# A change to a kernel

A Trainium2 kernel in raw Bass. Each change is traced through the code before it is run; then its result is given, and at the end why.

## The inputs

From the reference program:

~~~python
D_MODEL = 1024
BATCH = 1
SEQ = 128
DEPTH = 2
DEC_BATCH = 1
DEC_SEQ = 512
PAST_LEN = 128
GRID_W = 64
EPS = 1e-6
Q_BLOCK = 128
DA_H = 4
DA_HD = 64
DA_W = DA_H * 2 * DA_HD
ROPE_BASE = 10000.0
SSM_H = 8
SSM_P = 64
SSM_G = 2
SSM_HG = SSM_H // SSM_G
SSM_N = 128
SSM_DI = SSM_H * SSM_P
SSM_CHUNK = 128
CONV_W = 5
CONV_CH = SSM_DI + 2 * SSM_G * SSM_N
NA_H = 8
NA_HD = 64
NA_W = NA_H * NA_HD
WIN_R = 8
WIN_C = 16
QB_C = 16
IN_SIZES = (DA_W, DA_W, DA_W, SSM_DI, CONV_CH, 2 * SSM_H, NA_W, NA_W, NA_W)
IN_W = 3 * DA_W + SSM_DI + CONV_CH + 2 * SSM_H + 3 * NA_W
N_EXPERTS = 32
TOP_K = 4
EXPERT_FF = 128
SHARED_FF = 256
ROUTE_SCALE = 2.5
kernel_name = "hybrid_diffusion_trunk_step"
~~~

The reference program's inputs, by name, type and shape:

~~~text
x_prompt: float32 [1, 128, 1024]
x_sample: float32 [1, 512, 1024]
c: float32 [1, 1024]
cache_da_k: float32 [1, 2, 4, 128, 2, 64]
cache_da_v: float32 [1, 2, 4, 128, 128]
cache_na_k: float32 [1, 2, 8, 128, 64]
cache_na_v: float32 [1, 2, 8, 128, 64]
state_ssm_f: float32 [1, 2, 8, 64, 128]
state_ssm_b: float32 [1, 2, 8, 64, 128]
c_ctx: float32 [1024]
w_ada: float32 [2, 1024, 6144]
b_ada: float32 [2, 6144]
g_pre1: float32 [2, 1024]
g_post1: float32 [2, 1024]
g_pre2: float32 [2, 1024]
g_post2: float32 [2, 1024]
w_in: float32 [2, 1024, 4624]
w_gate: float32 [2, 1024, 3072]
da_lambda: float32 [2, 4, 64]
da_subln: float32 [2, 128]
ssm_conv_w: float32 [2, 5, 1024]
ssm_conv_b: float32 [2, 1024]
ssm_dt_bias: float32 [2, 2, 8]
ssm_a_log: float32 [2, 2, 8]
ssm_d: float32 [2, 8]
ssm_norm: float32 [2, 512]
na_rpb: float32 [2, 8, 15, 31]
w_br_da: float32 [2, 512, 1024]
w_br_ssm: float32 [2, 512, 1024]
w_br_na: float32 [2, 512, 1024]
w_out: float32 [2, 1024, 1024]
w_router: float32 [2, 1024, 32]
b_router: float32 [2, 32]
w_e_gate: float32 [2, 32, 1024, 128]
w_e_up: float32 [2, 32, 1024, 128]
w_e_down: float32 [2, 32, 128, 1024]
w_s_gate: float32 [2, 1024, 256]
w_s_up: float32 [2, 1024, 256]
w_s_down: float32 [2, 256, 1024]
~~~

## The kernel

This version passes the check below. Parts that the changes do not touch are left out, as marked.

~~~python
import math
from contextlib import ExitStack
import concourse.bass as bass
import numpy as np
from concourse import mybir
F32 = mybir.dt.float32
ALU = mybir.AluOpType
ACT = mybir.ActivationFunctionType
AX = mybir.AxisListType
P = 128
D = 1024
KT = D // P
DEPTH = 2
CTX = 128
LAT = 512
TOK = CTX + LAT
TILES = TOK // P
PAST = 128
# ... lines 19 to 21 left out
DA_H, DA_HD = 4, 64
NA_H, NA_HD = 8, 64
# ... lines 24 to 26 left out
WIN_R, WIN_C, QB_C = 8, 16, 16
NBLK = GRID_W // QB_C
# ... lines 29 to 32 left out
RPB_ROW = RPB_FRONT + RPB_R * WCOLS + 32
# ... lines 34 to 66 left out
def tok(t):
    return slice(t * P, (t + 1) * P)
# ... lines 69 to 106 left out
        self.sem, self.n = sem, 0
# ... lines 108 to 113 left out
def spread(ap, axis, n):
    ap = ap.unsqueeze(axis)
    shape = list(ap.shape)
    shape[axis] = n
    return ap.broadcast_to(shape)
# ... lines 119 to 125 left out
def load_section(cx, sp, L, i, first=False):
# ... lines 127 to 143 left out
    elif kind == "br":
        src = w[{"a": "w_br_da", "s": "w_br_ssm", "n": "w_br_na"}[which]]
# ... lines 146 to 160 left out
def project_fm(cx, pe, wide, c, lat, ctx, hT=None, kt_n=KT):
# ... lines 162 to 173 left out
        self.cx, self.L, self.which, self.banks, self.fold_bank = cx, L, which, banks, fold_bank
# ... lines 175 to 271 left out
        self.bias = tile[:, 128:144].rearrange("p (i k) -> p i k", i=2)
# ... lines 273 to 284 left out
    step = cx.vlink
# ... lines 286 to 303 left out
    step = cx.vlink
# ... lines 305 to 310 left out
def stage_first(nc, cx):
    w = cx.w
    L = 0
    with ExitStack() as st:
        def sb(name, shape):
            return st.enter_context(nc.sbuf_tensor(name, shape, F32))
# ... lines 317 to 322 left out
        sem = cx.sem
        ps = cx.ps
# ... lines 325 to 369 left out
        def _(act):
# ... lines 371 to 385 left out
            for k in range(KT):
                act.wait_ge(sem("xnT_ready"), k + 1)
                act.activation(cx.hT[:, k, CTX:TOK], ps[:, k % 4, :], ACT.Identity, scale=cx.mod_scale[:, 0, k, 1:2],
                               bias=cx.mod_shift[:, 0, k, 1:2]).then_inc(sem("h_lat_ready"), 1)
# ... lines 390 to 415 left out
def stage_ssm(nc, cx, L):
    w = cx.w
    sem = cx.sem
    LE, GT, GE, LT, ONES = cx.le, cx.gt, cx.ge, cx.lt, cx.ones
    with ExitStack() as st:
        def sb(name, shape):
            return st.enter_context(nc.sbuf_tensor(f"{name}_{L}", shape, F32))
# ... lines 423 to 437 left out
        cols = sb("ssm_cols", [P, 52])
# ... lines 439 to 448 left out
        ps = cx.ps
# ... lines 450 to 674 left out
        def _(act):
# ... lines 676 to 766 left out
            def squares(t):
                act.wait_ge(sem("y_done"), t + 1)
                if t >= 2:
                    act.wait_ge(sem("y_squares"), 2 * (t - 1))
                for g in range(SSM_G):
                    act.activation(xdd[:, t % 2, g * 256:(g + 1) * 256], xs[:, t, g * 256:(g + 1) * 256],
                                   ACT.Square, accum_out=st2[:, 0, 2 * t + g:2 * t + g + 1]).then_inc(
                        sem("y_squares"), 1)
            for t in range(TILES):
                for d in range(2):
# ... lines 777 to 780 left out
                    act.activation(mt[:, n % 3, :, :].rearrange("p h s -> p (h s)"),
                                   ps[:, 1:3, :].rearrange("p b s -> p (b s)"), ACT.Exp).then_inc(sem("seg_exp"), 1)
# ... lines 783 to 792 left out
            act.activation(st2[:, 1, :], st2[:, 0, :], ACT.Sqrt, scale=1.0 / 256, bias=cx.eps[:, :]).then_inc(
                sem("y_rms"), 1)
            for m in range(4):
                act.wait_ge(sem("ossm_turned"), m + 1)
                act.activation(cx.oT[:, m, CTX:TOK], ps[:, m % 2, :], ACT.Copy, scale=nrm[:, m:m + 1]).then_inc(
                    sem("ossm_lat"), 1)
        @block.gpsimd
        def _(pool):
# ... lines 801 to 821 left out
            for t in range(TILES):
# ... lines 823 to 830 left out
                pool.tensor_tensor(by_head(y), by_head(y), spread(hb[:, 2, 0:8], 2, SSM_P), ALU.mult).then_inc(
# ... lines 832 to 834 left out
        def _(dve):
# ... lines 836 to 841 left out
            dve.tensor_copy(cols[:, :], ps[:, 7, 0:52]).then_inc(sem("cols_ready"), 1)
# ... lines 843 to 864 left out
            dve.tensor_tensor(dv[:, 0], ps[:, 6, 0:80].rearrange("p (t h) -> p t h", h=16),
                              spread(hb[:, 0, :], 1, TILES), ALU.add).then_inc(sem("dt_read"), 1)
# ... lines 867 to 885 left out
            dve.tensor_tensor(a, dv[:, 3], spread(hb[:, 1, :], 1, TILES), ALU.mult).then_inc(sem("a_ready"), 1)
# ... lines 887 to 912 left out
            for t in range(TILES):
# ... lines 914 to 921 left out
                for d in range(2):
# ... lines 923 to 925 left out
                    dve.tensor_tensor(m4, m4, spread(cbm[:, d, :, :], 2, 4), ALU.mult).then_inc(sem("mt_ready"), 1)
# ... lines 927 to 945 left out
            for m in range(4):
                dve.wait_ge(sem("ossm_turned"), m + 1)
                dve.tensor_scalar(cx.oT[:, m, 0:CTX], ps[:, 2 + m % 2, 0:P], nrm[:, m:m + 1], None, ALU.mult).then_inc(
                    sem("ossm_ctx"), 1)
def stage_mix_s(nc, cx, L):
    sem = cx.sem
    ps = cx.ps
    with ExitStack() as st:
# ... lines 954 to 958 left out
        def _(pe):
            wide = section_ready(cx, pe, ("br", "s")).rearrange("p (k n) -> p k n", k=4)
            for m in range(KT):
# ... lines 962 to 964 left out
                project_fm(cx, pe, wide, slice(m * P, (m + 1) * P), ps[:, b, :], ps[:, b + 1, 0:P], cx.oT, 4).then_inc(
# ... lines 966 to 978 left out
HALF = TOK // 2
KH = KT // 2
def stage_mix(nc, cx, L, n, branch, g0):
    sem = cx.sem
    ps = cx.ps
# ... lines 984 to 986 left out
    first, second = slice(0, HALF), slice(HALF, TOK)
    with ExitStack() as st:
        def sb(name, shape):
            return st.enter_context(nc.sbuf_tensor(f"{name}{n}_{L}", shape, F32))
# ... lines 991 to 993 left out
        S = sb("mix_S", [P, 2, 4, KH, P])
        part = sb("mix_part", [P, 3, HALF])
        u2, u3, u4 = part[:, 0, :], part[:, 1, :], part[:, 2, :]
# ... lines 997 to 1003 left out
        def weights(eng, q):
            wide = section_ready(cx, eng, ("gate", g0 + q // 2)).rearrange("p (k n) -> p k n", k=KT)
            a = slice((q % 2) * 2 * P, (q % 2) * 2 * P + P)
            b = slice((q % 2) * 2 * P + P, (q % 2) * 2 * P + 2 * P)
# ... lines 1008 to 1025 left out
        def _(pe):
# ... lines 1027 to 1056 left out
            def branches(q):
# ... lines 1058 to 1060 left out
                for c in range(2):
                    for x, half in enumerate((first, second)):
                        for k in range(4):
                            ins = pe.matmul(ps[:, BR + 2 * c + x, 0:HALF], wb[:, k, (2 * q + c) * P:(2 * q + c + 1) * P],
                                            cx.oT[:, k, half], start=(k == 0), stop=(k == 3))
# ... lines 1066 to 1076 left out
        def _(act):
            for q in range(PAIRS):
                b = q % 2
                act.wait_ge(name("c11"), q + 1)
                act.activation(gate[:, b, 0, first], gate[:, b, 0, first], ACT.Tanh, scale=0.5)
                act.wait_ge(name("c22"), q + 1)
                act.activation(gate[:, b, 1, second], gate[:, b, 1, second], ACT.Tanh, scale=0.5)
                act.wait_ge(name("c21"), q + 1)
                act.activation(gate[:, b, 1, first], gate[:, b, 1, first], ACT.Tanh, scale=0.5)
                act.wait_ge(name("c12"), q + 1)
                act.activation(gate[:, b, 0, second], gate[:, b, 0, second], ACT.Tanh, scale=0.5).then_inc(
# ... lines 1088 to 1128 left out
                                      ALU.add).then_inc(name("gated"), 1)
            gates(0)
            for q in range(1, PAIRS):
                merge(q - 1)
                gates(q)
            merge(PAIRS - 1)
def stage_da(nc, cx, L):
    w = cx.w
# ... lines 1137 to 1143 stand in the diff
        qT = sb("da_qT", [P, DA_H, TOK])
        kT = sb("da_kT", [P, DA_H, KW])
        v = sb("da_v", [P, TILES + 1, 512])
        stage = sb("da_stage", [P, DA_H, P])
        rope = sb("da_rope", [P, 2, LAT])
        rt = sb("da_rt", [P, 2, LAT])
        e = sb("da_e", [P, 2, 2, PAST + LAT])
        aT = sb("da_aT", [P, 5, P])
        o = sb("da_o", [P, TILES, 512])
        sub = sb("da_sub", [P, P])
        lam = sb("da_lam", [P, 4, DA_HD])
        lk = sb("da_lk", [P, 2])
        ls = sb("da_ls", [P, 8])
        nmx = sb("da_nmx", [P, 2, 2])
        sm = sb("da_sm", [P, 2, 2])
# ... lines 1159 to 1164 stand in the diff
        else:
            ada = NoJob()
        block = st.enter_context(nc.Block())
        @block.sync
        def _(sp):
            sp.dma_start(stage[:, :, :], w["cache_da_k"].rearrange("o l h n t d -> (o l) h n (t d)")[
                bass.ds(L, 1)].rearrange("o h n d -> n (o h) d")).then_inc(sem("da_cache_k"), 16)
            sp.dma_start(v[:, 1, :].rearrange("p (h d) -> p h d", h=DA_H),
# ... lines 1173 to 1175 left out
            sp.dma_start(sub[:, :], w["da_subln"][bass.ds(L, 1)].broadcast_to([P, P])).then_inc(sem("da_small"), 16)
            sp.dma_start(lam[:, :, :].rearrange("p a b -> p (a b)"),
                         w["da_lambda"].rearrange("l a b -> l (a b)")[bass.ds(L, 1)].broadcast_to(
                             [P, 4 * DA_HD])).then_inc(sem("da_small"), 16)
# ... lines 1180 to 1182 left out
            sp.wait_ge(sem("da_k_staged"), 1)
            sp.dma_start(cx.new_da_k.rearrange("o l h n t d -> (o l) h n (t d)")[bass.ds(L, 1)].rearrange(
                "o h n d -> n (o h) d"), stage[:, :, :]).then_inc(sem("da_stored"), 16)
            sp.wait_ge(sem("da_v_out"), 1)
            sp.dma_start(cx.new_da_v.rearrange("o l h n d -> (o l) h n d")[bass.ds(L, 1)].rearrange(
                "o h n d -> n (o h) d"), v[:, 0, :].rearrange("p (h d) -> p h d", h=DA_H)).then_inc(
# ... lines 1189 to 1193 left out
        def _(pe):
            for n in range(8):
                q, m = n < 4, n % 4
                wide = section_ready(cx, pe, ("in", "dq" if q else "dk")).rearrange("p (k n) -> p k n", k=KT)
                if n >= 2:
                    pe.wait_ge(sem("da_lat_out"), n - 1)
                    pe.wait_ge(sem("da_ctx_out"), n - 1)
                c = slice(m * P, (m + 1) * P)
                project_fm(cx, pe, wide, c, ps[:, n % 2, :], ps[:, 2 + n % 2, 0:P]).then_inc(sem("da_mm"), 1)
                if m == 3:
                    pe.wait_ge(sem("da_mm"), n + 1)
                    pe.sem_inc(cx.ring_free, 1)
                if n >= 2:
                    src = (qT if n - 2 < 4 else kT)[:, (n - 2) % 4, -LAT:]
                    if n >= 4:
                        pe.wait_ge(sem("da_sin"), n - 3)
                    pe.matmul(ps[:, 4 + n % 2, :], cx.rot, src, start=True, stop=True).then_inc(sem("da_rot"), 1)
# ... lines 1211 to 1216 stand in the diff
                if t >= 2:
                    pe.wait_ge(sem("da_v_out"), t - 1)
                if t == 1:
                    ada.folded(pe, 2)
                project_tm(cx, pe, wide, t, ps[:, 6 + t % 2, :]).then_inc(sem("da_v_mm"), 1)
                if t == 0:
                    ada.folded(pe, 1)
                    ada.fold(pe, 7)
                if t < 2:
                    n = 8 + t
                    pe.wait_ge(sem("da_lat_out"), n - 1)
# ... lines 1228 to 1246 stand in the diff
                t, h = units[u]
                if u:
                    pe.wait_ge(sem("da_exp"), 2 * u - 1)
# ... lines 1250 to 1269 stand in the diff
                pe.transpose(ps[:, 7, 0:P], e[:, u % 2, 0, 0:P], cx.ident).then_inc(sem("da_turned"), 1)
# ... lines 1271 to 1280 stand in the diff
            for u in range(len(units)):
                if u + 1 < len(units):
                    scores(u + 1)
                if u:
# ... lines 1285 to 1299 stand in the diff
            for n in range(8):
                act.wait_ge(sem("da_mm"), n + 1)
                dst = qT if n < 4 else kT
                act.activation(dst[:, n % 4, -LAT:], ps[:, n % 2, :], ACT.Copy,
                               scale=DA_HD ** -0.5 if n < 4 else 1.0).then_inc(sem("da_lat_out"), 1)
                if n == 7:
                    ada.take_fold(act, 6)
                ada.take(act, n)
            ada.take_fold(act, 7)
            ada.settle(act)
# ... lines 1310 to 1369 stand in the diff
            def rope_chunk(n):
                x = (qT if n < 4 else kT)[:, n % 4, -LAT:]
                dve.wait_ge(sem("da_rot"), n + 1)
                r = rt[:, n % 2, :]
                dve.tensor_tensor(r, ps[:, 4 + n % 2, :], rope[:, 1, :], ALU.mult).then_inc(sem("da_sin"), 1)
                step(dve, dve.tensor_tensor(x, x, rope[:, 0, :], ALU.mult))
                dve.tensor_tensor(x, x, r, ALU.add).then_inc(sem("da_roped"), 1)
            dve.wait_ge(sem("da_small"), 64)
            step(dve, dve.tensor_tensor(lam[:, 0:4:2, :], lam[:, 0:4:2, :], lam[:, 1:4:2, :], ALU.mult))
            dve.tensor_reduce(ls[:, 0:2], lam[:, 0:4:2, :], AX.X, ALU.add).then_inc(sem("da_lam_sums"), 1)
            for n in range(8):
                dve.wait_ge(sem("da_mm"), n + 1)
                dve.tensor_scalar((qT if n < 4 else kT)[:, n % 4, 0:CTX], ps[:, 2 + n % 2, 0:P],
                                  DA_HD ** -0.5 if n < 4 else 1.0, None, ALU.mult).then_inc(sem("da_ctx_out"), 1)
# ... lines 1384 to 1390 stand in the diff
            step(dve, dve.tensor_scalar(sub[:, :], sub[:, :], lk[:, 1:2], None, ALU.mult))
# ... lines 1392 to 1411 stand in the diff
                                         op1=ALU.add).then_inc(sem("da_a_ready"), 1)
            def take(u):
                t, h = units[u]
# ... lines 1415 to 1442 stand in the diff
    ps = cx.ps
    KW = TOK + PAST
    ALLK = NKEY + PAST
    units = [(b, h) for b in range(1 + NBLK) for h in range(NA_H)]
    with ExitStack() as st:
        def sb(name, shape):
            return st.enter_context(nc.sbuf_tensor(f"{name}_{L}", shape, F32))
        qT = sb("na_qT", [P, 4, TOK])
        kT = sb("na_kT", [P, 4, KW])
# ... lines 1452 to 1456 left out
        bias = sb("na_bias", [P, 2, ALLK])
# ... lines 1458 to 1460 left out
        stage = sb("na_stage", [P, NA_H, NA_HD])
        mx = sb("na_mx", [P, 4])
        nmx = sb("na_nmx", [P, 4])
# ... lines 1464 to 1474 left out
        def _(sp):
            def load_raw(n):
                b, h = units[NA_H + n]
                at = h * RPB_ROW + RPB_FRONT + col0(b - 1) - QB_C * (b - 1)
                src = bass.AP(tensor=cx.rpb_scratch.tensor, offset=L * (NA_H * RPB_ROW) + at,
                              ap=[[WCOLS, ROWS], [1, QB_C], [1, NKEY]])
                sp.dma_start(raw[:, n % 4, :], src).then_inc(sem(f"na_raw{n % 4}"), 16)
            for n in range(4):
                load_raw(n)
            sp.dma_start(stage[:, :, :], w["cache_na_k"].rearrange("o l h n d -> (o l) h n d")[
# ... lines 1485 to 1490 left out
            for t in range(1, TILES):
                sp.wait_ge(sem("na_v_out"), t + 1)
                sp.dma_start(cx.v_scratch[tok(t - 1), :], vlo[:, t - 1, :]).then_inc(sem("na_v_dumped"), 16)
# ... lines 1494 to 1501 left out
            sp.dma_start(cx.new_na_k.rearrange("o l h n d -> (o l) h n d")[bass.ds(L, 1)].rearrange(
                "o h n d -> n (o h) d"), stage[:, :, :]).then_inc(sem("na_stored"), 16)
# ... lines 1504 to 1511 left out
        def _(pe):
# ... lines 1513 to 1519 left out
            for n in range(8):
# ... lines 1521 to 1525 left out
                c = slice(m * P, (m + 1) * P)
# ... lines 1527 to 1537 left out
            for c in range(4):
                ins = pe.transpose(ps[:, 0, c * P:(c + 1) * P],
                                   stage[:, 2 * c:2 * c + 2, :].rearrange("p h d -> p (h d)"), cx.ident)
            ins.then_inc(sem("na_kc_turned"), 1)
            for c in range(4):
                ins = pe.transpose(ps[:, 1, c * P:(c + 1) * P], kT[:, c, 0:CTX], cx.ident)
# ... lines 1544 to 1548 left out
            def scores(g):
                b, h = units[2 * g]
                if g >= 2:
                    if units[2 * g - 4][0] == 0:
# ... lines 1553 to 1556 left out
                q = [qT[64 * x:64 * x + 64, c, tok(b)] for x in range(2)]
                k = [kT[64 * x:64 * x + 64, c, :] for x in range(2)]
# ... lines 1559 to 1563 left out
                else:
                    j = b - 1
                    for x in range(2):
                        pe.matmul(out[x][:, 0:NKEY], q[x],
                                  grid(k[x][:, CTX + PAST:KW])[:, :, col0(j):col0(j) + WCOLS], start=True, stop=True)
                    for x in range(2):
                        pe.matmul(out[x][:, NKEY:ALLK], q[x], k[x][:, CTX:CTX + PAST], start=True,
                                  stop=True).then_inc(sem("na_scores"), 1)
            def turn(u):
# ... lines 1573 to 1575 left out
                for c in range(1 if units[u][0] == 0 else 3):
                    ins = pe.transpose(ps[:, 4 + u % 2, c * P:(c + 1) * P], pr[:, u % 2, c * P:(c + 1) * P], cx.ident)
                ins.then_inc(sem("na_turned"), 1)
            def values(u):
                b, h = units[u]
# ... lines 1581 to 1584 left out
                c = slice(h * 64, (h + 1) * 64)
# ... lines 1586 to 1615 left out
        def _(act):
            ada.load(act, 0)
            for t in range(TILES):
                act.wait_ge(sem("na_v_mm"), t + 1)
                dst = v0[:, 0, :] if t == 0 else vlo[:, t - 1, :]
                act.activation(dst, ps[:, 6 + t % 2, :], ACT.Copy).then_inc(sem("na_v_out"), 1)
            for n in range(8):
                act.wait_ge(sem("na_mm"), n + 1)
                if n < 4:
                    act.activation(reverse(qT[:, n, CTX:TOK].rearrange("p (j r c) -> p r j c", j=NBLK, r=ROWS), 1, 3),
                                   ps[:, n % 2, :].rearrange("p (r j c) -> p r j c", j=NBLK, r=ROWS), ACT.Copy,
                                   scale=NA_HD ** -0.5).then_inc(sem("na_lat_out"), 1)
                else:
                    act.activation(kT[:, n - 4, -LAT:], ps[:, n % 2, :], ACT.Copy).then_inc(sem("na_lat_out"), 1)
# ... lines 1630 to 1635 left out
            act.activation(kT[:, :, CTX:CTX + PAST], ps[:, 0, :].rearrange("p (h n) -> p h n", h=4),
                           ACT.Copy).then_inc(sem("na_kc_out"), 1)
            def evacuate(u):
# ... lines 1639 to 1642 left out
                act.activation(pT[:, u % 2, 0:c, :].rearrange("p c q -> p (c q)"), ps[:, 4 + u % 2, 0:c * P],
                               ACT.Copy).then_inc(sem("na_pT_out"), 1)
            for u, (b, h) in enumerate(units):
# ... lines 1646 to 1648 left out
                if b == 0:
                    act.activation(pr[:, u % 2, 0:CTX], ps[:, u % 4, 0:CTX], ACT.Exp, bias=nmx[:, u % 4:u % 4 + 1],
                                   accum_out=sm[:, b % 2, h:h + 1]).then_inc(sem("na_exp"), 1)
                else:
                    if h == 0 and b >= 2:
                        act.wait_ge(sem("na_o_out"), b - 1)
                    act.activation(pr[:, u % 2, :], pr[:, u % 2, :], ACT.Exp, bias=nmx[:, u % 4:u % 4 + 1],
                                   accum_out=sm[:, b % 2, h:h + 1]).then_inc(sem("na_exp"), 1)
# ... lines 1657 to 1660 left out
        def _(dve):
# ... lines 1662 to 1670 left out
            dve.tensor_copy(stage[:, :, :].rearrange("p h d -> p (h d)"), ps[:, 1, :]).then_inc(
                sem("na_k_staged"), 1)
            dve.wait_ge(sem("na_mask"), 16)
            def maxima(u):
                b, h = units[u]
                dve.wait_ge(sem("na_scores"), u + 1)
                if u >= 4:
                    dve.wait_ge(sem("na_exp"), u - 3)
                if b == 0:
                    dve.tensor_reduce(nmx[:, u % 4:u % 4 + 1], ps[:, u % 4, 0:CTX], AX.X, ALU.max,
                                      negate=True).then_inc(sem("na_max"), 1)
                    return
                n = u - NA_H
                dve.wait_ge(sem(f"na_raw{n % 4}"), 16 * (n // 4 + 1))
                dve.tensor_tensor(bias[:, u % 2, 0:NKEY], raw[:, n % 4, :], mask[:, b - 1, :], ALU.add).then_inc(
                    sem("na_bias_ready"), 1)
                dve.wait_ge(sem("na_bias_ready"), n + 1)
                if u >= 2:
                    dve.wait_ge(sem("na_turned"), u - 1)
                dve.tensor_tensor_reduce(out=pr[:, u % 2, :], in0=ps[:, u % 4, 0:ALLK], in1=bias[:, u % 2, :],
                                         scale=1.0, scalar=-3.0e38, op0=ALU.add, op1=ALU.max,
                                         accum_out=mx[:, u % 4:u % 4 + 1]).then_inc(sem("na_s_read"), 1)
                dve.wait_ge(sem("na_s_read"), n + 1)
                dve.tensor_scalar(nmx[:, u % 4:u % 4 + 1], mx[:, u % 4:u % 4 + 1], -1.0, None, ALU.mult).then_inc(
                    sem("na_max"), 1)
            def take(b):
# ... lines 1697 to 1701 left out
                dve.tensor_tensor(o[:, b % 2, :].rearrange("p (h d) -> p h d", h=NA_H),
                                  ps[:, 6, :].rearrange("p (h d) -> p h d", h=NA_H),
                                  spread(rc[:, b % 2, :], 2, NA_HD), ALU.mult).then_inc(sem("na_o_out"), 1)
            def spill(b):
                dve.wait_ge(sem("ona_turned"), b + 1)
                src = ps[:, 7, :].rearrange("p (c q) -> p c q", c=4)
                for c in range(4):
                    if b == 0:
                        dst, s = cx.oT[:, c, 0:CTX], src[:, c, :]
                    else:
                        dst = grid(cx.oT[:, c, CTX:TOK])[:, :, QB_C * (b - 1):QB_C * b]
# ... lines 1713 to 1723 left out
            dve.wait_ge(sem("na_o_mm"), len(units))
            dve.wait_ge(sem("na_exp"), len(units))
            take(NBLK)
            spill(NBLK)
def stage_tail(nc, cx, L, m, x):
    w = cx.w
    sem = cx.sem
    ps = cx.ps
    with ExitStack() as st:
        def sb(name, shape, dt=F32):
            return st.enter_context(nc.sbuf_tensor(f"{name}_{L}", shape, dt))
# ... lines 1735 to 2023 left out
        def _(act):
# ... lines 2025 to 2027 left out
            def modulate(t):
# ... lines 2029 to 2031 left out
                for k in range(4):
                    g = min(t, 1)
                    ins = act.activation(cx.hT[:, k, tok(t)], ps[:, 4, k * P:(k + 1) * P], ACT.Identity,
                                         scale=cx.mod_scale[:, 1, k, g:g + 1], bias=cx.mod_shift[:, 1, k, g:g + 1])
                ins.then_inc(sem("h_low"), 1)
            for t in range(TILES):
# ... lines 2038 to 2041 left out
                act.activation(xn[:, t, :].rearrange("p (b n) -> p b n", b=2), ps[:, b:b + 2, :], ACT.Square,
                               accum_out=ms[:, 0, t:t + 1]).then_inc(sem("mixed_sq"), 1)
                act.wait_ge(sem("mixed_sq"), t + 1)
                act.activation(ms[:, 1, t:t + 1], ms[:, 0, t:t + 1], ACT.Sqrt, scale=1.0 / D,
                               bias=cx.eps4[:, :]).then_inc(sem("mixed_rms"), 1)
# ... lines 2047 to 2054 left out
                act.activation(ms[:, 4, t:t + 1], ms[:, 3, t:t + 1], ACT.Sqrt, scale=1.0 / D,
                               bias=cx.eps[:, :]).then_inc(sem("n2_rms"), 1)
# ... lines 2057 to 2266 left out
def stage_combine(nc, cx, L, m, x):
    sem = cx.sem
    ps = cx.ps
    BUFS = 8
    more = L + 1 < DEPTH
    with ExitStack() as st:
        def sb(name, shape):
            return st.enter_context(nc.sbuf_tensor(f"{name}_{L}", shape, F32))
# ... lines 2275 to 2312 left out
        def _(act):
            def norm(t):
                act.wait_ge(sem("x2_ready"), t + 1)
                act.activation(junk[:, t, :], x[:, t, :], ACT.Square, accum_out=fs[:, 3, t:t + 1]).then_inc(
                    sem("n1_sq"), 1)
                act.wait_ge(sem("n1_sq"), t + 1)
                act.activation(fs[:, 4, t:t + 1], fs[:, 3, t:t + 1], ACT.Sqrt, scale=1.0 / D,
                               bias=cx.eps[:, :]).then_inc(sem("n1_rms"), 1)
                act.wait_ge(sem("n1_rstd"), t + 1)
                act.activation(xn[:, t, :], x[:, t, :], ACT.Copy, scale=fs[:, 5, t:t + 1]).then_inc(sem("n1_ready"), 1)
                act.wait_ge(sem("n1_turned"), t + 1)
                g = min(t, 1)
                for k in range(KT):
                    ins = act.activation(cx.hT[:, k, tok(t)], ps[:, 6 + k // 4, (k % 4) * P:(k % 4 + 1) * P],
                                         ACT.Identity, scale=cx.mod_scale[:, 0, k, g:g + 1],
                                         bias=cx.mod_shift[:, 0, k, g:g + 1])
                ins.then_inc(sem("n1_mod"), 1)
            for t in range(TILES):
# ... lines 2331 to 2334 left out
                act.activation(fs[:, 1, t:t + 1], fs[:, 0, t:t + 1], ACT.Sqrt, scale=1.0 / D,
                               bias=cx.eps[:, :]).then_inc(sem("co_rms"), 1)
# ... lines 2337 to 2341 left out
        def _(sp):
# ... lines 2343 to 2353 left out
            for t in range(TILES):
# ... lines 2355 to 2357 left out
                dst = cx.y_prompt[0] if t == 0 else cx.y_sample[0, tok(t - 1), :]
# ... lines 2359 to 2361 left out
        def _(dve):
# ... lines 2363 to 2378 left out
            def norm(t):
                dve.wait_ge(sem("n1_rms"), t + 1)
                dve.reciprocal(fs[:, 5, t:t + 1], fs[:, 4, t:t + 1]).then_inc(sem("n1_rstd"), 1)
# ... lines 2382 to 2410 left out
def trunk(nc, w, outs):
    cx = Cx()
    cx.layer = 0
    cx.w = w
    (cx.y_prompt, cx.y_sample, cx.new_da_k, cx.new_da_v, cx.new_na_k, cx.new_na_v, cx.new_ssm_f,
     cx.new_ssm_b) = outs
    cx.v_scratch = nc.dram_tensor("v_scratch", [LAT, 512], F32, kind="Internal").ap()
    cx.h_rows = nc.dram_tensor("h_rows", [TOK, D], F32, kind="Internal").ap()
    cx.y_rows = nc.dram_tensor("y_rows", [TOP_K * TOK + 4, D], F32, kind="Internal").ap()
    cx.gate_rows = nc.dram_tensor("gate_rows", [DEPTH, 2, 2, D], F32, kind="Internal").ap()
    cx.mod_parts = nc.dram_tensor("mod_parts", [DEPTH, 4, 8, D], F32, kind="Internal").ap()
    cx.rpb_scratch = nc.dram_tensor("rpb_scratch", [DEPTH * NA_H, RPB_ROW], F32, kind="Internal").ap()
    with ExitStack() as st:
        def sb(name, shape):
            return st.enter_context(nc.sbuf_tensor(name, shape, F32))
        base = sb("base", [P, 7 * P])
        cx.fold = sb("fold", [P, 32])
        cx.eps = sb("eps", [P, 1])
        cx.eps4 = sb("eps4", [P, 1])
        cx.ring = sb("ring", [P, SLOTS, 4096])
        cx.hT = sb("hT", [P, KT, TOK])
        cx.mod_scale = sb("mod_scale", [P, 2, KT, 2])
        cx.mod_shift = sb("mod_shift", [P, 2, KT, 2])
        cx.csT = sb("csT", [P, KT, 32])
        cx.ps = st.enter_context(nc.psum_tensor("ps", [P, 8, 512], F32))
        cx.ident, cx.rot, cx.le, cx.gt, cx.ge, cx.lt, cx.ones = (base[:, n * P:(n + 1) * P] for n in range(7))
        half_sems = {}
        def sem(name):
            if name not in half_sems:
                half_sems[name] = cx.half.enter_context(nc.semaphore(f"{name}_{cx.layer}"))
            return half_sems[name]
        cx.lay = []
# ... lines 2443 to 2454 left out
        cx.sem = sem
# ... lines 2456 to 2536 left out
~~~

## The check

Each version is built for the chip and then run in the instruction-level simulator with its race detector on. The run must end, and the outputs must be finite and agree with the reference within bounds. A version can fail by a data race, a semaphore race, a deadlock, NaN or inf, wrong values, a read of memory that it has not written, or a refusal by the build. The simulator fills memory that was never written with NaN and refuses most reads of bytes that still belong to an earlier tile.

## Change 1, to the kernel above

~~~diff
--- before.py
+++ after.py
@@ -1137,7 +1137,7 @@
     sem = cx.sem
     ps = cx.ps
     KW = TOK + PAST
-    units = [(t, h) for t in range(TILES) for h in range(DA_H)]
+    units = [(t, h) for t in range(1, TILES) for h in range(DA_H)]
     with ExitStack() as st:
         def sb(name, shape):
             return st.enter_context(nc.sbuf_tensor(f"{name}_{L}", shape, F32))
@@ -1159,6 +1159,10 @@
         rc = sb("da_rc", [P, 2, 2])
         co = sb("da_co", [P, 2])
         ss = sb("da_ss", [P, 3, 20])
+        cst = sb("da_cst", [P, 7, DA_H])
+        cnm, csm, crc, cco = cst[:, 0:2, :], cst[:, 2:4, :], cst[:, 4:6, :], cst[:, 6, :]
+        ce = e[:, 0, :, 0:DA_H * P].rearrange("p m (h k) -> p m h k", h=DA_H)
+        caT = aT[:, 0:DA_H, :]
         if L + 1 < DEPTH:
             ada = AdaJob(cx, "ada_d", L + 1, (0, 1, 2, 3, 6, 7, 4, 5), (6,), 7, sb("da_ada_w", [P, KT * SEC]),
                          cx.late[:, 0:2, 0:SEC], cx.late[0:2, 2, 0:SEC])
@@ -1211,6 +1215,38 @@
                 if n == 7:
                     ada.fold(pe, 6)
                 ada.products(pe, n)
+            def turn_caches():
+                pe.wait_ge(sem("da_cache_k"), 16)
+                pe.wait_ge(sem("da_ctx_out"), 8)
+                pe.wait_ge(sem("da_lat_out"), 8)
+                for h in range(DA_H):
+                    ins = pe.transpose(ps[:, 2, h * P:(h + 1) * P], stage[:, h, :], cx.ident)
+                ins.then_inc(sem("da_kc_turned"), 1)
+                for h in range(DA_H):
+                    ins = pe.transpose(ps[:, 3, h * P:(h + 1) * P], kT[:, h, 0:CTX], cx.ident)
+                ins.then_inc(sem("da_kc_turned"), 1)
+            def ctx_scores():
+                for h in range(DA_H):
+                    for m in range(2):
+                        part = slice(64 * m, 64 * m + 64)
+                        ins = pe.matmul(ps[:, m, h * P:(h + 1) * P], qT[part, h, 0:CTX], kT[part, h, 0:CTX], start=True,
+                                        stop=True)
+                        if h == DA_H - 1:
+                            ins.then_inc(sem("da_c_scores"), 1)
+            def ctx_turn():
+                pe.wait_ge(sem("da_c_ready"), 1)
+                pe.wait_ge(sem("da_kc_out"), 1)
+                for h in range(DA_H):
+                    ins = pe.transpose(ps[:, 2, h * P:(h + 1) * P], ce[:, 0, h, :], cx.ident)
+                ins.then_inc(sem("da_c_turned"), 1)
+            def ctx_values():
+                pe.wait_ge(sem("da_c_aT"), 1)
+                pe.wait_ge(sem("da_k_staged"), 1)
+                pe.wait_ge(sem("da_v_out"), 1)
+                for h in range(DA_H):
+                    ins = pe.matmul(ps[:, 3, h * P:(h + 1) * P], caT[:, h, :], v[:, 0, h * P:(h + 1) * P], start=True,
+                                    stop=True)
+                ins.then_inc(sem("da_c_mm"), 1)
             ada.taken(pe, 8)
             wide = section_ready(cx, pe, ("in", "dv")).rearrange("p (k n) -> p k n", k=KT)
             for t in range(TILES):
@@ -1228,19 +1264,17 @@
                     pe.wait_ge(sem("da_sin"), n - 3)
                     pe.matmul(ps[:, 4 + n % 2, :], cx.rot, kT[:, n - 6, -LAT:], start=True, stop=True).then_inc(
                         sem("da_rot"), 1)
+                if t == 0:
+                    turn_caches()
+                    ctx_scores()
+                if t == 2:
+                    ctx_turn()
+                if t == 3:
+                    ctx_values()
             pe.wait_ge(sem("da_v_mm"), TILES)
             pe.sem_inc(cx.ring_free, 1)
-            pe.wait_ge(sem("da_cache_k"), 16)
-            pe.wait_ge(sem("da_ctx_out"), 8)
-            pe.wait_ge(sem("da_lat_out"), 8)
-            for h in range(DA_H):
-                ins = pe.transpose(ps[:, 0, h * P:(h + 1) * P], stage[:, h, :], cx.ident)
-            ins.then_inc(sem("da_kc_turned"), 1)
-            for h in range(DA_H):
-                ins = pe.transpose(ps[:, 1, h * P:(h + 1) * P], kT[:, h, 0:CTX], cx.ident)
-            ins.then_inc(sem("da_kc_turned"), 1)
+            pe.wait_ge(sem("da_c_exp"), 2 * DA_H)
             pe.wait_ge(sem("da_kc_out"), 1)
-            pe.wait_ge(sem("da_k_staged"), 1)
             pe.wait_ge(sem("da_roped"), 8)
             pe.wait_ge(sem("da_v_out"), TILES)
             def scores(u):
@@ -1250,20 +1284,16 @@
                 q = [qT[64 * m:64 * m + 64, h, tok(t)] for m in range(2)]
                 k = [kT[64 * m:64 * m + 64, h, :] for m in range(2)]
                 b = [s_banks(2 * u + m) for m in range(2)]
-                if t == 0:
-                    for m in range(2):
-                        pe.matmul(ps[:, b[m], 0:CTX], q[m], k[m][:, 0:CTX], start=True, stop=True).then_inc(
-                            sem("da_scores"), 1)
-                else:
-                    for m in range(2):
-                        pe.matmul(ps[:, b[m], 0:320], q[m], k[m][:, CTX:CTX + 320], start=True, stop=True)
-                    for m in range(2):
-                        pe.matmul(ps[:, b[m] + 1, 0:320], q[m], k[m][:, CTX + 320:CTX + 640], start=True,
-                                  stop=True).then_inc(sem("da_scores"), 1)
+                if u == 1:
+                    pe.wait_ge(sem("da_c_taken"), 1)
+                for m in range(2):
+                    pe.matmul(ps[:, b[m], 0:320], q[m], k[m][:, CTX:CTX + 320], start=True, stop=True)
+                for m in range(2):
+                    pe.matmul(ps[:, b[m] + 1, 0:320], q[m], k[m][:, CTX + 320:CTX + 640], start=True,
+                              stop=True).then_inc(sem("da_scores"), 1)
             def turn(u):
                 pe.wait_ge(sem("da_a_ready"), u + 1)
-                keys = 1 if units[u][0] == 0 else 5
-                for c in range(1, keys):
+                for c in range(1, 5):
                     pe.transpose(ps[:, 6, (c - 1) * P:c * P], e[:, u % 2, 0, c * P:(c + 1) * P], cx.ident)
                 if u:
                     pe.wait_ge(sem("da_o_out"), u)
@@ -1271,10 +1301,9 @@
             def values(u):
                 t, h = units[u]
                 pe.wait_ge(sem("da_aT_out"), u + 1)
-                keys = 1 if t == 0 else 5
-                for c in range(keys):
-                    ins = pe.matmul(ps[:, 7, 256:384], aT[:, c, :], v[:, c + (t > 0), h * P:(h + 1) * P],
-                                    start=(c == 0), stop=(c == keys - 1))
+                for c in range(5):
+                    ins = pe.matmul(ps[:, 7, 256:384], aT[:, c, :], v[:, c + 1, h * P:(h + 1) * P], start=(c == 0),
+                                    stop=(c == 4))
                 ins.then_inc(sem("da_o_mm"), 1)
             pe.wait_ge(sem("da_cache_v"), 16)
             scores(0)
@@ -1285,15 +1314,17 @@
                     values(u - 1)
                 turn(u)
             values(len(units) - 1)
+            def turn_out(h, t):
+                out = ps[:, 4 + h // 2, (h % 2) * P:(h % 2 + 1) * P] if t == 0 else ps[:, h, tok(t - 1)]
+                return pe.transpose(out, o[:, t, h * P:(h + 1) * P], cx.ident)
+            pe.wait_ge(sem("da_exp"), 2 * len(units))
             pe.wait_ge(sem("da_normed"), 1)
             for h in range(DA_H):
-                if h >= 2:
-                    pe.wait_ge(sem("oda_lat"), h - 1)
-                    pe.wait_ge(sem("oda_ctx"), h - 1)
-                for t in range(TILES):
-                    out = ps[:, 2 + h % 2, 0:P] if t == 0 else ps[:, h % 2, tok(t - 1)]
-                    ins = pe.transpose(out, o[:, t, h * P:(h + 1) * P], cx.ident)
-                ins.then_inc(sem("oda_turned"), 1)
+                for t in range(TILES - 1):
+                    turn_out(h, t)
+            pe.wait_ge(sem("da_normed"), 2)
+            for h in range(DA_H):
+                turn_out(h, TILES - 1).then_inc(sem("oda_turned"), 1)
         @block.scalar
         def _(act):
             ada.load(act, 0)
@@ -1310,60 +1341,77 @@
             act.wait_ge(sem("da_small"), 64)
             act.wait_ge(sem("da_lam_sums"), 1)
             act.activation(ls[:, 2:4], ls[:, 0:2], ACT.Exp).then_inc(sem("da_lam_exp"), 1)
-            for t in range(TILES):
+            def v_out(t):
                 act.wait_ge(sem("da_v_mm"), t + 1)
                 act.activation(v[:, t if t == 0 else t + 1, :], ps[:, 6 + t % 2, :], ACT.Copy).then_inc(
                     sem("da_v_out"), 1)
-            act.wait_ge(sem("da_kc_turned"), 2)
-            act.activation(kT[:, :, CTX:CTX + PAST], ps[:, 0, :].rearrange("p (h n) -> p h n", h=DA_H),
+            v_out(0)
+            act.wait_ge(sem("da_kc_turned"), 1)
+            act.activation(kT[:, :, CTX:CTX + PAST], ps[:, 2, :].rearrange("p (h n) -> p h n", h=DA_H),
                            ACT.Copy).then_inc(sem("da_kc_out"), 1)
+            for m in range(2):
+                act.wait_ge(sem("da_c_max"), m + 1)
+                for h in range(DA_H):
+                    act.activation(ce[:, m, h, :], ps[:, m, h * P:(h + 1) * P], ACT.Exp, bias=cnm[:, m, h:h + 1],
+                                   accum_out=csm[:, m, h:h + 1]).then_inc(sem("da_c_exp"), 1)
+            v_out(1)
+            v_out(2)
+            act.wait_ge(sem("da_c_turned"), 1)
+            act.activation(caT.rearrange("p h q -> p (h q)"), ps[:, 2, :], ACT.Copy).then_inc(sem("da_c_aT"), 1)
+            v_out(3)
+            v_out(4)
             def evacuate(u):
                 act.wait_ge(sem("da_turned"), u + 1)
                 if u:
                     act.wait_ge(sem("da_o_mm"), u)
-                if units[u][0]:
-                    act.activation(aT[:, 1:5, :].rearrange("p c q -> p (c q)"), ps[:, 6, :], ACT.Copy)
+                else:
+                    act.wait_ge(sem("da_c_mm"), 1)
+                act.activation(aT[:, 1:5, :].rearrange("p c q -> p (c q)"), ps[:, 6, :], ACT.Copy)
                 act.activation(aT[:, 0, :], ps[:, 7, 0:P], ACT.Copy).then_inc(sem("da_aT_out"), 1)
             def exps(u, m):
-                t = units[u][0]
                 n = 2 * u + m
                 if u >= 2:
                     act.wait_ge(sem("da_turned"), u - 1)
+                else:
+                    act.wait_ge(sem("da_c_turned"), 1)
                 act.wait_ge(sem("da_max"), n + 1)
                 b = s_banks(n)
-                if t == 0:
-                    src, dst = ps[:, b, 0:CTX], e[:, u % 2, m, 0:CTX]
-                else:
-                    src = ps[:, b:b + 2, 0:320]
-                    dst = e[:, u % 2, m, :].rearrange("p (x k) -> p x k", x=2)
+                src = ps[:, b:b + 2, 0:320]
+                dst = e[:, u % 2, m, :].rearrange("p (x k) -> p x k", x=2)
                 act.activation(dst, src, ACT.Exp, bias=nmx[:, u % 2, m:m + 1],
                                accum_out=sm[:, u % 2, m:m + 1]).then_inc(sem("da_exp"), 1)
             def squares(t):
-                act.wait_ge(sem("da_o_out"), (t + 1) * DA_H)
-                if t == 0:
+                if t:
+                    act.wait_ge(sem("da_o_out"), t * DA_H)
+                    act.wait_ge(sem("da_squares"), t * DA_H)
+                else:
+                    act.wait_ge(sem("da_c_taken"), 1)
                     act.wait_ge(sem("da_roped"), 8)
-                else:
-                    act.wait_ge(sem("da_squares"), t * DA_H)
                 for h in range(DA_H):
                     act.activation(rt[:, 0, h * P:(h + 1) * P], o[:, t, h * P:(h + 1) * P], ACT.Square,
                                    accum_out=ss[:, 0, t * DA_H + h:t * DA_H + h + 1]).then_inc(sem("da_squares"), 1)
+            def root(a, b):
+                act.wait_ge(sem("da_squares"), b * DA_H)
+                act.activation(ss[:, 1, a * DA_H:b * DA_H], ss[:, 0, a * DA_H:b * DA_H], ACT.Sqrt,
+                               scale=1.0 / (2 * DA_HD), bias=cx.eps[:, :]).then_inc(sem("da_rms"), 1)
             exps(0, 0)
             exps(0, 1)
             for u in range(len(units)):
                 if u + 1 < len(units):
                     exps(u + 1, 0)
+                    exps(u + 1, 1)
+                else:
+                    root(0, TILES - 1)
                 evacuate(u)
-                if u + 1 < len(units):
-                    exps(u + 1, 1)
+                if u == 2:
+                    squares(0)
                 if u % DA_H == 1 and u > DA_H:
-                    squares(u // DA_H - 1)
+                    squares(u // DA_H)
             squares(TILES - 1)
-            act.wait_ge(sem("da_squares"), 20)
-            act.activation(ss[:, 1, :], ss[:, 0, :], ACT.Sqrt, scale=1.0 / (2 * DA_HD), bias=cx.eps[:, :]).then_inc(
-                sem("da_rms"), 1)
+            root(TILES - 1, TILES)
             for h in range(DA_H):
                 act.wait_ge(sem("oda_turned"), h + 1)
-                act.activation(cx.oT[:, h, CTX:TOK], ps[:, h % 2, :], ACT.Copy).then_inc(sem("oda_lat"), 1)
+                act.activation(cx.oT[:, h, CTX:TOK], ps[:, h, :], ACT.Copy).then_inc(sem("oda_lat"), 1)
         @block.vector
         def _(dve):
             step = cx.vlink
@@ -1384,7 +1432,10 @@
                 if n >= 2:
                     rope_chunk(n - 2)
             rope_chunk(6)
-            rope_chunk(7)
+            for m in range(2):
+                dve.wait_ge(sem("da_c_scores"), m + 1)
+                dve.tensor_reduce(cnm[:, m, :], ps[:, m, :].rearrange("p (h k) -> p h k", h=DA_H), AX.X, ALU.max,
+                                  negate=True).then_inc(sem("da_c_max"), 1)
             dve.wait_ge(sem("da_lam_exp"), 1)
             step(dve, dve.tensor_tensor(ls[:, 4:5], ls[:, 3:4], ls[:, 2:3], ALU.subtract))
             step(dve, dve.tensor_tensor(ls[:, 5:6], ls[:, 4:5], lk[:, 0:1], ALU.subtract))
@@ -1392,20 +1443,32 @@
             dve.wait_ge(sem("da_kc_turned"), 2)
             dve.tensor_copy(stage[:, :, :].rearrange("p h d -> p (h d)"), ps[:, 1, :]).then_inc(
                 sem("da_k_staged"), 1)
+            rope_chunk(7)
+            dve.wait_ge(sem("da_c_exp"), 2 * DA_H)
+            step(dve, dve.reciprocal(crc, csm))
+            step(dve, dve.tensor_tensor(cco, csm[:, 0, :], crc[:, 1, :], ALU.mult))
+            step(dve, dve.tensor_scalar(cco, cco, ls[:, 5:6], None, ALU.mult))
+            for h in range(DA_H):
+                ins = dve.scalar_tensor_tensor(out=ce[:, 0, h, :], in0=ce[:, 1, h, :], scalar=cco[:, h:h + 1],
+                                               in1=ce[:, 0, h, :], op0=ALU.mult, op1=ALU.add)
+            ins.then_inc(sem("da_c_ready"), 1)
+            dve.wait_ge(sem("da_c_mm"), 1)
+            dve.tensor_tensor(o[:, 0, :].rearrange("p (h d) -> p h d", h=DA_H),
+                              ps[:, 3, :].rearrange("p (h d) -> p h d", h=DA_H), spread(crc[:, 0, :], 2, P),
+                              ALU.mult).then_inc(sem("da_c_taken"), 1)
             def maxima(u, m):
                 n = 2 * u + m
                 dve.wait_ge(sem("da_scores"), n + 1)
                 b = s_banks(n)
                 if n >= 4:
                     dve.wait_ge(sem("da_exp"), n - 3)
-                src = ps[:, b, 0:CTX] if units[u][0] == 0 else ps[:, b:b + 2, 0:320]
-                dve.tensor_reduce(nmx[:, u % 2, m:m + 1], src, AX.X if units[u][0] == 0 else AX.XY, ALU.max,
-                                  negate=True).then_inc(sem("da_max"), 1)
+                dve.tensor_reduce(nmx[:, u % 2, m:m + 1], ps[:, b:b + 2, 0:320], AX.XY, ALU.max, negate=True).then_inc(sem("da_max"), 1)
             def combine(u):
-                keys = CTX if units[u][0] == 0 else PAST + LAT
                 dve.wait_ge(sem("da_exp"), 2 * u + 2)
+                if u >= 2:
+                    dve.wait_ge(sem("da_o_out"), u - 1)
                 step(dve, dve.reciprocal(rc[:, u % 2, :], sm[:, u % 2, :]))
-                e0, e1 = e[:, u % 2, 0, 0:keys], e[:, u % 2, 1, 0:keys]
+                e0, e1 = e[:, u % 2, 0, :], e[:, u % 2, 1, :]
                 step(dve, dve.tensor_scalar(co[:, u % 2:u % 2 + 1], sm[:, u % 2, 0:1], rc[:, u % 2, 1:2], ls[:, 5:6],
                                             ALU.mult, ALU.mult))
                 dve.scalar_tensor_tensor(out=e0, in0=e1, scalar=co[:, u % 2:u % 2 + 1], in1=e0, op0=ALU.mult,
@@ -1415,28 +1478,31 @@
                 dve.wait_ge(sem("da_o_mm"), u + 1)
                 dve.tensor_scalar(o[:, t, h * P:(h + 1) * P], ps[:, 7, 256:384], rc[:, u % 2, 0:1], None,
                                   ALU.mult).then_inc(sem("da_o_out"), 1)
+            def norm(tiles, n):
+                cols = slice(DA_H * tiles[0], DA_H * (tiles[-1] + 1))
+                dve.wait_ge(sem("da_rms"), n)
+                step(dve, dve.reciprocal(ss[:, 2, cols], ss[:, 1, cols]))
+                for t in tiles:
+                    for h in range(DA_H):
+                        x = o[:, t, h * P:(h + 1) * P]
+                        ins = dve.scalar_tensor_tensor(out=x, in0=x, scalar=ss[:, 2, t * 4 + h:t * 4 + h + 1],
+                                                       in1=sub[:, :], op0=ALU.mult, op1=ALU.mult)
+                ins.then_inc(sem("da_normed"), 1)
             maxima(0, 0)
             maxima(0, 1)
             for u in range(len(units)):
+                combine(u)
                 if u + 1 < len(units):
                     maxima(u + 1, 0)
-                combine(u)
+                    maxima(u + 1, 1)
                 if u:
                     take(u - 1)
-                if u + 1 < len(units):
-                    maxima(u + 1, 1)
+            norm(range(TILES - 1), 1)
             take(len(units) - 1)
-            dve.wait_ge(sem("da_rms"), 1)
-            step(dve, dve.reciprocal(ss[:, 2, :], ss[:, 1, :]))
-            for t in range(TILES):
-                for h in range(DA_H):
-                    x = o[:, t, h * P:(h + 1) * P]
-                    ins = dve.scalar_tensor_tensor(out=x, in0=x, scalar=ss[:, 2, t * 4 + h:t * 4 + h + 1],
-                                                   in1=sub[:, :], op0=ALU.mult, op1=ALU.mult)
-            ins.then_inc(sem("da_normed"), 1)
+            norm(range(TILES - 1, TILES), 2)
             for h in range(DA_H):
                 dve.wait_ge(sem("oda_turned"), h + 1)
-                dve.tensor_copy(cx.oT[:, h, 0:CTX], ps[:, 2 + h % 2, 0:P]).then_inc(sem("oda_ctx"), 1)
+                dve.tensor_copy(cx.oT[:, h, 0:CTX], ps[:, 4 + h // 2, (h % 2) * P:(h % 2 + 1) * P]).then_inc(sem("oda_ctx"), 1)
 def stage_na(nc, cx, L):
     w = cx.w
     sem = cx.sem
~~~

### Trace

1. Hunks in order.
- `units` drops tile 0: 16 units instead of 20.
- New SBUF `cst` [P,7,4], split into `cnm`, `csm`, `crc`, `cco`; `ce` aliases `e[:,0]`; `caT` aliases `aT[:,0:4]`.
- PE gains `turn_caches` (banks 2 and 3), `ctx_scores` (banks 0 and 1), `ctx_turn` (bank 2) and `ctx_values` (bank 3).
- These are called after v trips 0, 0, 2 and 3. The old cache transposes (banks 0 and 1) go, and the `da_k_staged` wait moves into `ctx_values`.
- `scores`, `turn` and `values` lose the tile 0 arms; `scores(1)` waits on `da_c_taken`.
- Output turns use banks 0-3 (latent) and 4-5 (context), gated by `da_normed` 1 and 2.
- ACT: `v_out` split up, cache copy from bank 2, context exps, `caT` copy, new `squares` and `root` order.
- DVE: context maxima, `rope_chunk(7)` later, context combine and take, `norm` in two parts, `oT` copy from banks 4-5.

2. New storage. `cst` is 28 fp32, 112 bytes per partition. `ce` takes 512 of the 640 columns of each `e[:,0,m]`; `caT` takes 4 of 5 slots. The shapes fit, and the growth is small.

3. PE trip t=0. `v` goes to bank 6, and the rotation with n=8 goes to bank 4 after `da_sin` >= 5. `turn_caches` waits for `da_ctx_out` 8 (banks 2, 3 read out, context `qT`/`kT` written) and `da_lat_out` 8 (banks 0, 1 read out). It writes the four `stage` transposes to bank 2 (`da_kc_turned` 1) and the four `kT[:, h, 0:CTX]` transposes to bank 3 (`da_kc_turned` 2). `ctx_scores` then fills bank 0 with m=0 and bank 1 with m=1, each 4 x 128 = 512 columns. The eighth matmul's increment gives `da_c_scores` 2.

4. Who reads each of these banks?
- Bank 2: ACT, `ps[:, 2, :]` into `kT[:, :, CTX:CTX + PAST]` after `da_kc_turned` 1. It matches.
- Banks 0 and 1: DVE maxima after `da_c_scores` m+1, then ACT exps after `da_c_max` m+1. They match.
- Bank 3, the turned context keys: the DVE line after `dve.wait_ge(sem("da_kc_turned"), 2)` is still `dve.tensor_copy(stage[:, :, :].rearrange("p h d -> p (h d)"), ps[:, 1, :])`. That is bank 1, where the old transposes went.

5. What does bank 1 hold at that point? DVE has passed `da_c_scores` 2 two operations earlier in its stream, so `ctx_scores` has finished and bank 1 holds q.k for m=1, heads 0 to 3. The next writer of bank 1 can only be `scores`, after `da_v_mm` 5 and behind `ctx_values`, which waits on `da_k_staged` 1. So on every schedule the copy reads finite scores, indexed [query, h, key].

6. Does `stage` reach an output? SP waits on `da_k_staged` 1 and sends `stage` to `cx.new_da_k` rows L. No later printed write fixes `stage`. The output `new_da_k` therefore carries scaled scores in place of keys, in both layers. No other printed line reads bank 3 before `ctx_values` overwrites it.

7. Does the misplaced read also race? After `da_c_max` 2, ACT reads bank 1 for four exps while DVE does the small `ls` steps and then this copy of bank 1. Nothing orders the two reads. The Trainium skill's PSUM page says that two engines reading one bank and quadrant at once also collide. Whether the check's detector counts a pair of reads is not shown; no bytes are written by either side. It remains a second candidate.

8. Context chain for deadlock. ACT: `v_out(0)`, kT copy, 8 exps, `v_out(1)`, `v_out(2)`, `caT`, `v_out(3)`, `v_out(4)`. PE t=2 needs `da_v_out` 1, and `ctx_turn` needs `da_c_ready`. DVE reaches that after `rope_chunk(7)`, which needs `da_rot` 8, given by PE in t=1. PE t=3 needs `da_v_out` 2, given after the exps. `ctx_values` needs `da_c_aT`, given before `v_out(3)`. `ctx_values` gives `da_c_mm`, so DVE can do `da_c_taken`. There is no cycle.

9. Aliases. `exps(0, m)` overwrites `e[:,0]` after `da_c_turned` 1, which follows `da_c_ready` and so the DVE reads of `ce[:, 1]`. `evacuate(0)` overwrites `aT` after `da_c_mm` 1. Both are closed. `cco` and `crc` are chained by `step`; `csm` is covered by `da_c_exp` 8.

10. Bank 3 again: `ctx_values` output is read by DVE before `da_c_taken`, yet on PE only `scores(1)` waits for that. Does `scores(0)` touch bank 3? It uses `s_banks(0)` and `s_banks(1)`, whose definition is left out. If n=1 maps to bank 2, this is a race; if it maps to bank 4, the wait at u=1 suffices. The printed lines do not decide it.

11. Unit loop, middle trip u=5. PE: `scores(6)` needs `da_exp` 11, `values(4)` needs `da_aT_out` 5, `turn(5)` needs `da_a_ready` 6 and `da_o_out` 5. DVE: `combine(5)` needs `da_exp` 12 and `da_o_out` 4, which protects `rc[:,1]`; then the maxima for n=12, 13, then `take(4)`. ACT: `exps(6, m)` need `da_turned` 5, then `evacuate(5)`, then `squares(1)` on `da_o_out` 4. All are met in order.

12. End. `squares` 0-3 run at u=2, 5, 9, 13, giving `da_squares` 16 for `root(0, 4)` at u=15. `norm` on tiles 0-3 waits on `da_rms` 1, `take(15)` follows, then `squares(4)` on `da_o_out` 16 and `root(4, 5)` give `da_rms` 2. PE transposes wait on `da_exp` 32, so banks 0-5 are free. Context turns land in banks 4 and 5, which DVE reads under `oda_turned`; ACT reads bank h. They agree.

13. Weighing. The copy from bank 1 is certain on every schedule: `new_da_k` receives finite m=1 scores instead of keys. The pair of reads on bank 1 and the unseen `s_banks` mapping could show up as a race first, but neither is established. The forecast is that the run ends and `new_da_k` disagrees with the reference.

Verdict before the run: it gives wrong values (chance of passing: 3 in 100).

### Result

The version failed with a data race.

~~~text
PsumBankConflict: PSUM bank conflict (core 0): DVE READ(ps) and the earlier Activation READ(ps) both use PSUM bank 1, partitions 0-31, and nothing orders them: the earlier instruction is Activation instruction #177 and engine DVE is only synchronized with Activation instructions through #169.
Prior Instruction I-2712 : ACT Activation out=[dt.float32@da_e_0_set+768:[[2560, 128], [1, 128]], dt.float32@da_cst_0_set+13:[[28, 128], [1, 1]]] in=[dt.float32@ps_set+640:[[4096, 128], [1, 128]], dt.float32@da_cst_0_set+5:[[28, 128], [1, 1]], 1, 0] func=ActivationFunctionType.Exp  update:S[da_c_exp_0]++1
Current Instruction I-2996 : DVE TensorCopy wait:S[da_kc_turned_0]>=2 out=[dt.float32@da_stage_0_set:[[512, 128], [1, 512]]] in=[dt.float32@ps_set+512:[[4096, 128], [1, 512]]]  update:S[da_k_staged_0]++1
~~~

## Trying a fix

Steps 4 and 7 found it: I-2996, the DVE TensorCopy from ps+512 waiting for `da_kc_turned` 2, still reads bank 1 against Exp I-2712 at ps+640. The repair must supply bank 3, where `turn_caches` puts the context keys; an added wait would still stage scores.

~~~diff
--- before.py
+++ after.py
@@ -1442,5 +1442,5 @@
             step(dve, dve.tensor_scalar(sub[:, :], sub[:, :], lk[:, 1:2], None, ALU.mult))
             dve.wait_ge(sem("da_kc_turned"), 2)
-            dve.tensor_copy(stage[:, :, :].rearrange("p h d -> p (h d)"), ps[:, 1, :]).then_inc(
+            dve.tensor_copy(stage[:, :, :].rearrange("p h d -> p (h d)"), ps[:, 3, :]).then_inc(
                 sem("da_k_staged"), 1)
             rope_chunk(7)
~~~

The copy now reads the bank that `da_kc_turned` 2 orders, ACT keeps bank 1 to itself, and `ctx_values` cannot overwrite bank 3 before `da_k_staged` 1. No count changes. The remaining risk is the left-out `s_banks`: if `scores(0)` writes bank 3, it races with the DVE read before `da_c_taken`, for which on PE only `scores(1)` waits. That placement likely reflects a mapping that leaves bank 3 to unit 1, so a pass is expected. Chance of passing: 88 in 100.

The patched version failed with a data race.

~~~text
PsumBankConflict: PSUM bank conflict (core 0): PE WRITE(ps) and the earlier DVE READ(ps) both use PSUM bank 3, partitions 0-31, and nothing orders them: the earlier instruction is DVE instruction #233 and engine PE is only synchronized with DVE instructions through #232. Two engines may not access one 2048-byte PSUM bank within the same 32-partition quadrant at the same time, reads included and whether or not their bytes overlap (here partitions 0-127 on DVE and 0-127 on PE): the bank is one single-ported RAM per partition and the hardware does not arbitrate. On trn2 the NEFF runs to completion and NRT reports TRAINIUM_NC_ERROR_TYPE_PSUM_COLLISION (NRT_EXEC_COMPLETED_WITH_ERR, code 1004), a colliding read can return corrupted data and a colliding Activation or DVE write is mostly dropped; measured for every pairing of a PE write, an Activation read or write and a DVE read or write in one block, clean across quadrants and across banks. Order the two with a semaphore wait, or put them on different banks. (neuron-cc's scheduler fences such pairs, in a pass concourse does not run; Tile s
~~~

### A second try, on top of the first

The first fault is gone; another that it hid now shows, which step 10 left open. A PE write of bank 3 is unordered after DVE #233, with PE synchronized through #232; the text is cut before its instruction lines. #232 fits the last `ce` combine, giving `da_c_ready`, which `ctx_turn` waits for; #233 then fits the `tensor_tensor` reading `ps[:, 3, :]` into `o[:, 0, :]`. That read follows `da_c_mm`, given by PE itself, so `ctx_values` is ordered and PE runs on. `scores(0)` has no wait for `da_c_taken`; `scores(1)` has. So the writer is likely `scores(0)`, with the left-out `s_banks(1)` covering bank 3. The change set this off with `if u == 1:`. The repair must put the wait before the first score matmul, at u == 0, which covers all later units too.

~~~diff
--- before.py
+++ after.py
@@ -1285,5 +1285,5 @@
                 k = [kT[64 * m:64 * m + 64, h, :] for m in range(2)]
                 b = [s_banks(2 * u + m) for m in range(2)]
-                if u == 1:
+                if u == 0:
                     pe.wait_ge(sem("da_c_taken"), 1)
                 for m in range(2):
~~~

Every score write now follows the DVE read of bank 3, whatever `s_banks` returns. No cycle arises: `da_c_taken` needs only `da_c_mm`, which `ctx_values` gives earlier in the PE stream, and DVE reaches it before `maxima(0, 0)`. Steps 8, 9, 11 and 12 hold, and no count changes. What remains is a further fault behind this one, in the unit loop or the output turns. Chance of passing: 90 in 100.

The patched version passed the check.

The bank 3 read and the wait at `u == 0` together pass the check (not run on a chip) and cure both faults. That `scores(0)` was the writer rests on the left-out `s_banks`; the first try's guess at it was then wrong. The wait also holds back the n=0 scores; one before the n=1 matmuls would likely do.

## Why change 1 failed

The rule, from the message: two engines on one PSUM bank and the same 32-partition quadrant need an order, even read against read.

Before the change, the key transposes filled bank 1 and ACT took the cache keys from bank 0. Between those transposes and the output turns, ACT could read bank 1 only for the units' exps, after `scores`, and TensorE waited for `da_k_staged` 1 before any `scores`.

The second fault falls under the same rule. A wait that frees a bank has to stand before the first write that reaches it. TensorE's own `da_c_mm` tells it that the values are in bank 3, not that DVE has read them; `da_c_taken` tells it that.

A chip would be harmed. The Trainium skill's PSUM page says ScalarE and VectorE reads of one bank and quadrant that overlap raise `PSUM_COLLISION` and mostly return wrong data. Without any overlap, `new_da_k` would still get scores (not run).

The trace in hindsight. Steps 4 to 7 found the line and the exact pair. Step 7 then left open "Whether the check's detector counts a pair of reads", and step 13 ranked wrong values first.

The check runs with its race detector on. The PSUM page cited in step 7 includes reads against reads. An unordered pair is met during the run, while `new_da_k` can be compared only afterwards. Step 13's claim that the race was not "established" also fails: step 7 had already shown that no semaphore joins the reads.

Step 5's "two operations earlier" miscounts. After the last `da_c_max` reduction come three instructions, two on `ls` and one on `sub`; step 7 omits the `sub` one.

Step 10's doubt about `scores(0)` and bank 3 was well placed. The run of the first try met an unordered TensorE write of bank 3, and the patched version, which waits at `u == 0`, passed. That `s_banks(1)` covers bank 3 remains likely, since its definition is left out.

To carry over. When a change moves a PSUM result to another bank, match every reader to the new bank. Check a reader left on the old bank against whatever other engine now reads or writes there: it is a conflict where nothing orders the two. Do this before ranking the wrong values it produces. Then check that the wait for the new bank's last reader stands before the first later write to that bank.
